# A change to a kernel

A Trainium2 kernel in raw Bass. Each change is traced through the code before it is run; then its result is given, and at the end why.

## The inputs

From the reference program:

~~~python
D_MODEL = 1024
BATCH = 1
SEQ = 1024
DEPTH = 1
DEC_BATCH = 1
DEC_SEQ = 32
PAST_LEN = 256
CHUNK = 64
N_META = 16
A_HEADS = 8
A_KV_HEADS = 2
A_GROUP = A_HEADS // A_KV_HEADS
A_HEAD_DIM = 64
A_Q = A_HEADS * A_HEAD_DIM
A_KV = A_KV_HEADS * A_HEAD_DIM
IDX_HEADS = 8
IDX_DIM = 64
IDX_Q = IDX_HEADS * IDX_DIM
TOPK_MAX = 256
Q_BLOCK = 128
B_HEADS = 4
B_KEY_DIM = 128
B_VAL_DIM = 128
B_KW = B_HEADS * B_KEY_DIM
B_WIDTH = B_HEADS * B_VAL_DIM
REC_BLOCK = 16
D_FF = 2816
ALPHA = (2.0 * DEPTH) ** 0.25
BETA = (8.0 * DEPTH) ** -0.25
LN_EPS = 1e-5
RMS_EPS = 1e-6
NEG_INF = -1e30
IN_SPLIT = (A_Q, A_KV, A_KV, IDX_Q, IDX_DIM, IDX_HEADS, B_KW, B_KW, B_WIDTH, B_WIDTH, D_MODEL, D_MODEL)
IN_TOTAL = A_Q + 2 * A_KV + IDX_Q + IDX_DIM + IDX_HEADS + 2 * B_KW + 2 * B_WIDTH + 2 * D_MODEL
kernel_name = 'hybrid_dsa_hgrn2_streaming_step'
_drawn_inputs = setup_inputs
def setup_inputs(seed: int = 0) -> dict:
    key = jax.random.key(seed)
    ks = iter(jax.random.split(key, 64))
    def nrm(shape, scale=1.0):
        return jax.random.normal(next(ks), shape, jnp.float32) * scale
    din = D_MODEL ** -0.5
    in_scales = (din, din, din * BETA, din, din, din, din, din, din * BETA, din, din, din)
    w_in = jnp.concatenate([nrm((DEPTH, D_MODEL, n), s) for n, s in zip(IN_SPLIT, in_scales)], axis=-1)
    return {
        'x_prompt': nrm((BATCH, SEQ, D_MODEL)),
        'x_sample': nrm((DEC_BATCH, DEC_SEQ, D_MODEL)),
        'cache_k': nrm((DEPTH, DEC_BATCH, PAST_LEN, A_KV_HEADS, A_HEAD_DIM)),
        'cache_v': nrm((DEPTH, DEC_BATCH, PAST_LEN, A_KV_HEADS, A_HEAD_DIM), BETA),
        'cache_kidx': nrm((DEPTH, DEC_BATCH, PAST_LEN, IDX_DIM)),
        'state_hgrn': nrm((DEPTH, DEC_BATCH, B_HEADS, B_KEY_DIM, B_VAL_DIM), 0.5),
        'meta': nrm((N_META, D_MODEL)),
        'ln1_g': 1.0 + nrm((DEPTH, D_MODEL), 0.02),
        'ln1_b': nrm((DEPTH, D_MODEL), 0.02),
        'ffn1_wg': nrm((DEPTH, D_MODEL, D_FF), din),
        'ffn1_wu': nrm((DEPTH, D_MODEL, D_FF), din),
        'ffn1_wd': nrm((DEPTH, D_FF, D_MODEL), (D_FF ** -0.5) * BETA),
        'w_in': w_in,
        'lb_param': nrm((DEPTH + 1, B_KW), 0.1),
        'g_norm': 1.0 + nrm((DEPTH, B_HEADS, B_VAL_DIM), 0.02),
        'w_a_proj': nrm((DEPTH, A_Q, D_MODEL), (A_Q ** -0.5) * BETA),
        'w_b_proj': nrm((DEPTH, B_WIDTH, D_MODEL), (B_WIDTH ** -0.5) * BETA),
        'w_out': nrm((DEPTH, D_MODEL, D_MODEL), din * BETA),
        'ln2_g': 1.0 + nrm((DEPTH, D_MODEL), 0.02),
        'ln2_b': nrm((DEPTH, D_MODEL), 0.02),
        'ffn2_wg': nrm((DEPTH, D_MODEL, D_FF), din),
        'ffn2_wu': nrm((DEPTH, D_MODEL, D_FF), din),
        'ffn2_wd': nrm((DEPTH, D_FF, D_MODEL), (D_FF ** -0.5) * BETA),
        'ln3_g': 1.0 + nrm((DEPTH, D_MODEL), 0.02),
        'ln3_b': nrm((DEPTH, D_MODEL), 0.02),
    }
def setup_inputs(seed=0):
    import zlib
    import numpy as np
    out = dict(_drawn_inputs(seed))
    spreads = {}
    factors = {'cache_k': 5.162,
     'cache_v': 3.524,
     'cache_kidx': 3.097,
     'state_hgrn': 3.796,
     'g_norm': 33.451,
     'ln2_g': 7.743,
     'ln2_b': 16.633,
     'ln3_g': 22.963,
     'ln3_b': 23.809}
    for name, (base, spread) in spreads.items():
        noise = np.random.default_rng([zlib.crc32(name.encode()), seed]).standard_normal(out[name].shape)
        drawn = base * np.exp(spread * noise) if base else spread * noise
        out[name] = __import__('jax').numpy.asarray(drawn.astype(out[name].dtype))
    for name, factor in factors.items():
        out[name] = (out[name] * factor).astype(out[name].dtype)
    return out
~~~

## The kernel

This version passes the check below. Parts that the changes do not touch are left out, as marked.

~~~python
import math
from contextlib import ExitStack
import concourse.bass as bass
from concourse import mybir
F32 = mybir.dt.float32
F32R = mybir.dt.float32r
BF16 = mybir.dt.bfloat16
I32 = mybir.dt.int32
ALU = mybir.AluOpType
ACT = mybir.ActivationFunctionType
AX = mybir.AxisListType
P = 128
D = 1024
KD = D // P
N_META, SEQ, DEC, PAST = 16, 1024, 32, 256
LP = N_META + SEQ
T = LP + DEC
# ... lines 18 to 25 left out
HEADS, DH = 8, 64
# ... lines 27 to 31 left out
BH, DK = 4, 128
RB = 80
NRB = LP // RB
# ... lines 35 to 50 left out
class Core:
    IDENT, Y, H_HI, H_LO = 0, 512, 34816, 69120
    UP_RAW, UP_HI, UP_LO, DN_RAW, DN_HI, DN_LO = 103424, 119808, 136192, 152576, 160768, 168960
    HID_HI, HID_LO, GATE, PROD, NORM, SPARE, END = 177152, 185728, 194304, 197376, 200448, 210304, 212832
    SCORE, KK, RQ, AK, AV, DIST0 = 119808, 160768, 177920, 195072, 199360, 203648
# ... lines 56 to 66 left out
    def at(self, offset, name, shape, dtype=F32):
        return self.nc.alloc_sbuf_tensor_at(name, shape, dtype, offset=BASE + offset)
    def ps(self, stack, name, shape):
        return stack.enter_context(self.nc.psum_tensor(name, shape, F32))
# ... lines 71 to 75 left out
        at = self.next
# ... lines 77 to 80 left out
    t0, n = TT[tile]
    a, b = max(t0, r0), min(t0 + n, r1)
    return (a - t0, b - a, a - r0) if b > a else None
def store_rows(eng, rows, prompt, sample, signal):
    full = LP // P
    rest = LP - full * P
    eng.dma_start(prompt[0:full * P, :].rearrange("(n p) m -> p n m", p=P), rows[:, 0:full, :]).then_inc(signal, 16)
    eng.dma_start(prompt[full * P:LP, :], rows[0:rest, full, :]).then_inc(signal, 16)
    eng.dma_start(sample, rows[rest:rest + DEC, full, :]).then_inc(signal, 16)
    return 48
class Load:
    SLOT = [0, 1, 0, 1, 0, 1, 0, 0, 0]
    BEFORE = {2: 0, 3: 1, 4: 2, 5: 3, 6: 4, 7: 6, 8: 7}
    def __init__(self, c, dram):
# ... lines 95 to 97 left out
        with ExitStack() as st:
            c.ps(st, "ld_others", [P, 4 * 512])
            self.psT = [c.ps(st, f"ld_ps{i}", [P, KD * P]) for i in (1, 0)][::-1]
# ... lines 101 to 103 left out
    def load(self, sp, t):
        for name, r0, r1 in (("meta", 0, N_META), ("x_prompt", N_META, LP), ("x_sample", LP, T)):
# ... lines 106 to 108 left out
    def identity(self, pool):
# ... lines 110 to 112 left out
        pool.affine_select(out=ident[:], in_=ident[:], compare_op=ALU.not_equal, fill=1.0, base=0,
                           pattern=[[-1, P]], channel_multiplier=1).then_inc(self.ident_ready, 1)
    def turn(self, pe, t):
        t0, n = TT[t]
        if t == 0:
            pe.wait_ge(self.ident_ready, 2)
        pe.wait_ge(self.x_in[t], 16 * sum(bool(token_rows(t, *r)) for r in ((0, N_META), (N_META, LP), (LP, T))))
# ... lines 120 to 129 left out
        t0, n = TT[t]
# ... lines 131 to 135 left out
    def rests(self, dve, t):
        dve.wait_ge(self.hi_done, t + 1)
        dve.wait_ge(self.y_done, t + 1)
        dve.tensor_tensor(self.cols(self.c.h_lo, t), self.cols(self.c.y, t), self.cols(self.c.h_hi, t).bitcast(F32),
                          ALU.subtract).then_inc(self.lo_done, 1)
class Norm:
# ... lines 142 to 157 left out
        t0, w = CHUNKS[n]
        return t[:, k0:k1, t0:t0 + w]
    def bank(self, n):
        return self.banks[n % 2][:, 0:CHUNKS[n][1]]
    def mean(self, pe, n):
# ... lines 163 to 165 left out
        for k in range(KD):
            mm = pe.matmul(self.bank(n), self.ones[:], self.cols(self.c.y, n, k, k + 1)[:, 0, :], start=k == 0, stop=k == KD - 1)
        mm.then_inc(self.mean_mm, 1)
    def variance(self, pe, n):
        pe.wait_ge(self.centred, 2 * n + 2)
        for p in range(4):
            x = 4 * n + p
            pe.wait_ge(self.sq_done, x + 1)
            for i in range(2):
                mm = pe.matmul(self.bank(n), self.ones[:], self.sq[:, x % 2, i, 0:CHUNKS[n][1]],
# ... lines 176 to 187 left out
    def deviation(self, act, n):
# ... lines 189 to 193 left out
        act.activation(self.sd[:, 0:CHUNKS[n][1]], self.bank(n), ACT.Sqrt, bias=self.eps[:]).then_inc(self.sd_done, 1)
    def heads(self, act, n):
        for q in range(2):
            act.wait_ge(self.scaled, 2 * n + q + 1)
            for k in range(4 * q, 4 * q + 4):
                y = self.cols(self.c.y, n, k, k + 1)
                act.activation(y, y, ACT.Identity, bias=self.beta[:, k:k + 1],
                               scale=self.gamma[:, k:k + 1]).then_inc(self.shifted, 1)
            act.wait_ge(self.shifted, KD * n + 4 * q + 4)
            act.activation(self.cols(self.c.h_hi, n, 4 * q, 4 * q + 4), self.cols(self.c.y, n, 4 * q, 4 * q + 4),
                           ACT.Copy).then_inc(self.hi_done, 1)
# ... lines 205 to 207 left out
    def rests(self, dve, n):
        for q in range(2):
            dve.wait_ge(self.hi_done, 2 * n + q + 1)
            dve.tensor_tensor(self.cols(self.c.h_lo, n, 4 * q, 4 * q + 4), self.cols(self.c.y, n, 4 * q, 4 * q + 4),
                              self.cols(self.c.h_hi, n, 4 * q, 4 * q + 4).bitcast(F32), ALU.subtract).then_inc(self.lo_done, 1)
    def centre(self, dve, n):
        dve.wait_ge(self.mean_mm, n + 1)
        w = CHUNKS[n][1]
        for q in range(2):
            y = self.cols(self.c.y, n, 4 * q, 4 * q + 4)
            dve.tensor_tensor(y, y, self.bank(n).unsqueeze(1).broadcast_to([P, 4, w]), ALU.subtract).then_inc(self.centred, 1)
# ... lines 219 to 228 left out
class Ffn:
# ... lines 230 to 232 left out
    def __init__(self, c, st, dram, name):
# ... lines 234 to 237 left out
        at = lambda o, n, s, d=F32: c.at(o, f"{name}_{n}", s, d)
# ... lines 239 to 241 left out
        self.up_lo = at(c.UP_LO, "up_lo", [P, 2, 2, KD, P], F32R)
# ... lines 243 to 246 left out
        ps = [c.ps(st, f"{name}_ps{'gu'[m]}{i}", [P, 512]) for i in range(3) for m in range(2)]
        self.ps_gate, self.ps_up = ps[0::2], ps[1::2]
        self.ps_dn = [c.ps(st, f"{name}_psd{i}", [P, 512]) for i in range(2)]
# ... lines 250 to 255 left out
    def load_up_first(self, sp, j):
        for i, w in enumerate((self.wg, self.wu)):
# ... lines 258 to 311 left out
    def up_half(self, pe, x, j, n, m, banks=3):
        t0, w = CHUNKS[n]
        ps = (self.ps_gate, self.ps_up)[m][x % banks]
        for k in range(KD):
            mm = product3(pe, ps[:, 0:w], self.up_hi[:, j, m, k, :], self.up_lo[:, j, m, k, :],
# ... lines 317 to 330 left out
        t0, w = CHUNKS[n]
# ... lines 332 to 356 left out
        t0, w = CHUNKS[n]
# ... lines 358 to 371 left out
        t0, w = CHUNKS[n]
# ... lines 373 to 390 left out
def front(c, block, dram, st):
# ... lines 392 to 454 left out
    def _(act):
# ... lines 456 to 478 left out
        norm.heads(act, 0)
    @block.vector
    def _(dve):
        for t in range(3):
            ld.rests(dve, t)
        f.rest_up(dve, 0, 0)
        f.rest_up(dve, 0, 1)
        for k, j, n in f.BY_CHUNK:
# ... lines 487 to 489 left out
            if k < 2:
                for t in range(3 * k + 3, 3 * k + 6):
                    ld.rests(dve, t)
# ... lines 493 to 508 left out
class LastNorm:
# ... lines 510 to 513 left out
    def __init__(self, c, dram, name):
# ... lines 515 to 524 left out
        with ExitStack() as st:
            pairs = [c.ps(st, f"{name}_psA{i}", [P, D]) for i in range(3)]
# ... lines 527 to 531 left out
    def stored(self, tile):
        R = self.ROWS
        return sum(bool(token_rows(t, *r)) for t in range(tile % R, tile + 1, R) for r in ((N_META, LP), (LP, T)))
# ... lines 535 to 537 left out
    def stores(self, sp):
        R = self.ROWS
        for t in range(self.NT):
            sp.wait_ge(self.shifted, t + 1)
            for dst, r0, r1 in ((self.dram["y_prompt"], N_META, LP), (self.dram["y_sample"], LP, T)):
# ... lines 543 to 548 left out
        t0, n = TT[t]
# ... lines 550 to 614 left out
QUERY_COLS = [(0, LP, DEC), (DEC, N_META, SEQ)]
class QueryStack:
    def __init__(self, c, name, stack, pairs):
        self.stack, self.pairs = stack, pairs
        self.hi_done, self.lo_done, self.crossed = (c.sem(f"{name}_{n}") for n in ("qhi", "qlo", "qx"))
    def parts(self, n, tile):
        for i, head in enumerate(self.pairs[n]):
            here, there = (slice(0, DH), slice(DH, P)) if i == 0 else (slice(DH, P), slice(0, DH))
            for at, t0, w in QUERY_COLS:
                yield here, there, head, slice(at, at + w), tile[here, t0:t0 + w]
    def heads(self, act, n, tile):
        for here, _, head, cols, q in self.parts(n, tile):
            act.activation(self.stack[here, head, cols], q, ACT.Copy).then_inc(self.hi_done, 1)
    def rests(self, dve, n, tile):
        for i, (here, _, head, cols, q) in enumerate(self.parts(n, tile)):
            dve.wait_ge(self.hi_done, 4 * n + i + 1)
            dve.tensor_tensor(q, q, self.stack[here, head, cols].bitcast(F32), ALU.subtract).then_inc(self.lo_done, 1)
        for i, (_, there, head, cols, q) in enumerate(self.parts(n, tile)):
            dve.wait_ge(self.lo_done, 4 * n + i + 1)
            dve.tensor_copy(self.stack[there, head, cols], q).then_inc(self.crossed, 1)
def product_stacked(pe, out, queries, k_hi, k_lo):
    pe.matmul(out, queries, k_hi, start=True, stop=False)
    return pe.matmul(out, queries, k_lo, start=False, stop=True)
class Projection:
    FIRST = 4
    def __init__(self, c, name, w, tiles, ps):
        self.c, self.w, self.tiles, self.banks = c, w.rearrange("(k p) m -> p k m", p=P), tiles, len(ps)
# ... lines 642 to 647 left out
        self.ps = ps
        self.loaded = [c.sem(f"{name}_loaded{i}") for i in range(2)]
        self.hi_done, self.lo_done, self.mm, self.drained = (
            c.sem(f"{name}_{n}") for n in ("hi_done", "lo_done", "mm", "drained"))
        F = self.FIRST
        order = [(n, i) for i in range(3) for n in range(F)] + [(n, i) for n in range(F, len(tiles)) for i in range(3)]
        self.at = {x: k for k, x in enumerate(order)}
# ... lines 655 to 657 left out
        for col, m, at in self.tiles[n]:
# ... lines 659 to 672 left out
    def multiply(self, pe, n, i):
        t0, w = CHUNKS[i]
        m = self.at[n, i]
        pe.wait_ge(self.lo_done, n + 1)
        if m >= self.banks:
            pe.wait_ge(self.drained, m - self.banks + 1)
        for k in range(KD):
            mm = product3(pe, self.ps[m % self.banks][:, 0:w], self.hi[self.buffer(n)][:, k, :], self.lo[self.buffer(n)][:, k, :],
                          self.c.h_hi[:, k, t0:t0 + w], self.c.h_lo[:, k, t0:t0 + w], k == 0, k == KD - 1)
        mm.then_inc(self.mm, 1)
    def drain(self, act, n, i, outs, func=ACT.Copy, scale=1.0):
        t0, w = CHUNKS[i]
        m = self.at[n, i]
        act.wait_ge(self.mm, m + 1)
        act.activation(outs[:, t0:t0 + w], self.ps[m % self.banks][:, 0:w], func, scale=scale).then_inc(self.drained, 1)
# ... lines 688 to 690 left out
    at, out = 0, {}
# ... lines 692 to 699 left out
PROJECTED = ([("iq", j) for j in range(4)] + [("ik", 0)] + [("f", j) for j in range(4)] + [("rq", j) for j in range(4)]
# ... lines 701 to 703 left out
COLUMN = {"iq": C_IQ, "ik": C_IK, "f": C_BF, "rq": C_BQ, "ak": C_AK, "av": C_AV, "ga": C_GA, "gb": C_GB, "bi": C_BI, "bg": C_BG}
# ... lines 705 to 718 left out
class Decay:
# ... lines 720 to 737 left out
    def per_block(self, t):
        return t[:, 0:LP].rearrange("p (n t) -> p n t", t=RB)
# ... lines 740 to 743 left out
    def constants(self, pool):
# ... lines 745 to 749 left out
        pool.memset(keep[:, LP:LP + 1], 0.0).then_inc(self.cst, 1)
        pool.affine_select(out=causal[:], in_=causal[:], compare_op=ALU.is_ge, fill=0.0, base=0,
                           pattern=[[1, RB]], channel_multiplier=-1).then_inc(self.cst, 1)
# ... lines 753 to 769 left out
        h, t0 = self.quarters[n % self.NQ]
# ... lines 771 to 781 left out
    def sums(self, dve, h):
        fx, kk, rest, d, g = self.fx, self.kk, self.rest, self.d, self.g
        b_mid, b_end, NRT = self.b_mid, self.b_end, self.NRT
        base = 7 * h
# ... lines 786 to 792 left out
        dve.wait_ge(d, base + 2)
        rows = self.per_block(fx[:, h, :])
        for out, a, b in ((b_mid, RB // 2, LP + DEC // 2), (b_end, RB - 1, T - 1)):
            dve.tensor_copy(out[:, h, 0:NRB], rows[:, :, a]).then_inc(d, 1)
            dve.tensor_copy(out[:, h, NRB:NRT], fx[:, h, b:b + 1]).then_inc(d, 1)
        dve.wait_ge(d, base + 6)
        dve.tensor_scalar(fx[:, h, LP:T], fx[:, h, LP:T], b_mid[:, h, NRB:NRT], None, ALU.subtract).then_inc(d, 1)
        dve.wait_ge(d, base + 7)
        dve.tensor_tensor(rows, rows, b_mid[:, h, 0:NRB].unsqueeze(2).broadcast_to([P, NRB, RB]),
                          ALU.subtract).then_inc(self.scanned, 1)
        if h == BH - 1:
            base = 7 * BH
            dve.tensor_tensor(g[:, :, 0:NRT], b_end[:], b_mid[:], ALU.subtract).then_inc(d, 1)
            dve.tensor_copy(g[:, :, NRT:NRT + 1], b_mid[:, :, NRB:NRT]).then_inc(d, 1)
            dve.wait_ge(d, base + 2)
            dve.tensor_tensor(g[:, :, 0:NRB - 1], g[:, :, 0:NRB - 1], b_mid[:, :, 1:NRB], ALU.add).then_inc(self.g_done, 1)
    def scale_quarter(self, dve, n):
        h, t0 = self.quarters[n % self.NQ]
# ... lines 811 to 813 left out
class Recurrence:
# ... lines 815 to 828 left out
    def span(self, m):
        return (m * RB, RB) if m < NRB else (LP, DEC)
# ... lines 831 to 840 left out
        t0, w = self.span(n)
# ... lines 842 to 847 left out
        t0, w = self.span(n)
# ... lines 849 to 853 left out
        t0, w = self.span(n)
# ... lines 855 to 861 left out
        t0, w = self.span(n)
# ... lines 863 to 869 left out
        t0, w = self.span(n)
# ... lines 871 to 885 left out
    def keep_turned(self, act, n, dst, done, turned):
        t0, w = self.span(n)
# ... lines 888 to 891 left out
        act.activation(dst[0:w, n % 2, :], self.ps_kv[0:w, :], ACT.Copy).then_inc(done, 1)
    def sample_state_grown(self, dve):
        by_head = self.by_head
        dve.wait_ge(self.st_in, 16)
        dve.memset(self.state[:, 0], 0.0).then_inc(self.zero_done, 1)
        dve.tensor_tensor(by_head(self.sample_state[:]), by_head(self.sample_state[:]),
                          self.g[:, :, self.NRT:self.NRT + 1].broadcast_to([P, BH, DK]), ALU.mult).then_inc(self.st_done, 1)
    def mask(self, dve, n):
        t0, w = self.span(n)
        dve.wait_ge(self.att_mm, n + 1)
        if n >= 2:
            dve.wait_ge(self.out_mm, n - 1)
        dst = self.att[0:w, n % 2, 0:BH * w]
        dve.tensor_scalar(dst, self.ps_ao[0:w, 0:BH * w], 1e30, -1e30, ALU.min, ALU.max).then_inc(self.bounded, 1)
        dve.wait_ge(self.bounded, n + 1)
        dve.tensor_tensor(self.by_head(dst), self.by_head(dst),
                          self.causal[0:w, 0:w].unsqueeze(1).broadcast_to([w, BH, w]), ALU.mult).then_inc(self.att_done, 1)
    def add(self, dve, n):
        by_head = self.by_head
        dve.wait_ge(self.st_mm, n + 1)
        dve.wait_ge(self.st_done, n + 1)
        if n == 0:
            dve.wait_ge(self.zero_done, 1)
        dve.tensor_tensor(self.grown_state[:], self.state[:, n % 2] if n < NRB else self.sample_state[:], self.ps_u[:],
                          ALU.add).then_inc(self.sum_done, 1)
        dve.wait_ge(self.sum_done, n + 1)
        if n >= 1:
            dve.wait_ge(self.out_mm, n)
        dve.tensor_tensor(by_head(self.state[:, 1 - n % 2]), by_head(self.grown_state[:]),
                          self.g[:, :, n:n + 1].broadcast_to([P, BH, DK]), ALU.mult).then_inc(self.st_done, 1)
    def keep_out(self, dve, n):
        t0, w = self.span(n)
        dve.wait_ge(self.out_mm, n + 1)
# ... lines 925 to 931 stand in the diff
    NI, NTL = 5, len(tiles)
    FIRST_BI = PROJECTED.index(("bi", 0))
# ... lines 934 to 939 stand in the diff
    banks = [c.ps(st, f"{n}", [P, 512]) for n in ("ixp_ps0", "ixp_ps1", "ixp_ps2", "ixp_ps3", "ix_ps0", "ix_ps1", "ix_ps2", "ix_misc")]
    pr = Projection(c, "ixp", dram["w_in"], tiles, banks[0:4])
    ps_s, ps_misc = banks[4:7], banks[7]
    low = Region(c, 139328, c.DN_RAW)
    scratch, dist = low.take("ix_scratch", [P, 2 * LP]), low.take("ix_dist", [P, LP])
    relu = scratch[:, 0:3 * 512].rearrange("p (n k) -> p n k", n=3)
    run = scratch[:, 0:LP]
    eq = scratch[:, LP:2 * LP].bitcast(BF16).rearrange("p (n k) -> p n k", n=2)
    high = Region(c, 204224, c.NORM + 9728)
    ks_t = high.take("ix_ks_t", [P, NS])
    ks_hi, ks_lo = high.take("ix_ks_hi", [P, NS], F32R), high.take("ix_ks_lo", [P, NS], F32R)
    spare = Region(c, c.SPARE, c.END)
    kidx_rows, wi = spare.take("ix_kidx_rows", [P, 2, P]), spare.take("ix_wi", [P, NB + 1, 8])
    qscale, cnt = spare.take("ix_qscale", [P, 4]), spare.take("ix_cnt", [P, NB])
    u, flip, trial, take = (spare.take(f"ix_{n}", [P, NB], I32) for n in ("u", "flip", "trial", "take"))
    bit_i, bit_f = spare.take("ix_bit_i", [P, 1], I32), spare.take("ix_bit_f", [P, 1])
    need = spare.take("ix_need", [P, NB])
    k_hi, k_lo = c.k_hi, c.k_lo
    stage = c.at(c.STAGE, "ix_stage", [P, 2, T])
    dc = c.decay = Decay(c, dram, spare)
    c.ka_hi, c.ka_lo = c.at(c.Y, "ka_hi", [P, 2, LP], F32R), c.at(c.Y + 8 * LP, "ka_lo", [P, 2, LP], F32R)
    c.k_tok, c.v_tok = c.at(c.K_TOK, "k_tok", [P, len(TT), P]), c.at(c.V_TOK, "v_tok", [P, len(TT), P])
    halves = (slice(0, DH), slice(DH, P))
    by_tokens = [(src, dst, TT[t:t + 4], t) for src, dst in ((c.ak, c.k_tok), (c.av, c.v_tok)) for t in range(0, len(TT), 4)]
    ka_hi_done, ka_lo_done, tok_mm, tok_done, tok_out = (sem(n) for n in ("kahi", "kalo", "tok_mm", "tok", "tok_out"))
    queries = QueryStack(c, "ix", c.q_stack, [(2 * j, 2 * j + 1) for j in range(4)])
    k_hi_done, k_lo_done, ks_hi_done, ks_lo_done = (sem(n) for n in ("khi", "klo", "kshi", "kslo"))
    ki_turned, ki_done, ki_out = sem("ki_turned"), sem("ki_done"), sem("ki_out")
    kidx_in, wi_turned, wi_done, kidx_mm, ks_done, k_crossed = (
        sem(n) for n in ("kidx_in", "wi_mm", "wi", "kidx_mm", "ks", "kx"))
    s_mm, relu_done, acc_done = sem("s_mm"), sem("relu"), sem("acc")
    qs_set, dist_set, d = sem("qs"), sem("dist"), sem("d")
    spilled, late_spilled = [sem(f"spilled{i}") for i in range(3)], [sem(f"late_spilled{i}") for i in range(2)]
    searched = sem("searched")
    h_out = [sem(f"h_out{i}") for i in range(3)]
    units = []
    for b in list(range(1, NB)) + ["s"]:
        for h in range(HEADS):
# ... lines 978 to 984 stand in the diff
    order = tail_order()
    blocks = [(n, b, QB) for n, b in enumerate(range(1, NB))] + [(NB - 1, "s", DEC)]
    def scores(b, rows):
        at, keys = SCORE_AT[b]
        return c.score[0:rows, at:at + keys]
    @block.sync
    def _(sp):
        norm.load(sp, dram)
        sp.wait_ge(f.up_lo_done, 2 * GROUPS)
        pr.load(sp, 0)
        pr.load(sp, 1)
        for half in range(2):
            sp.dma_start(kidx_rows[:, :, half * DH:(half + 1) * DH],
                         dram["cache_kidx"].rearrange("(n p) d -> p n d", p=P)).then_inc(kidx_in, 16)
        pr.load(sp, 2)
        pr.load(sp, 3)
        for n in range(3):
# ... lines 1002 to 1013 stand in the diff
        n_out = store_rows(sp, c.k_tok, dram["new_k_p"], dram["new_k_s"], tok_out)
        n_out += store_rows(sp, c.v_tok, dram["new_v_p"], dram["new_v_s"], tok_out)
        sp.wait_ge(tok_out, n_out)
    @block.gpsimd
    def _(pool):
        pr.split_lo(pool, 0)
# ... lines 1020 to 1027 stand in the diff
            pr.split_lo(pool, n)
    @block.tensor
    def _(pe):
        norm.ready(pe, 0)
        pe.wait_ge(f.prod_done, 6 * GROUPS)
        pr.multiply(pe, 0, 0)
        norm.variance(pe, 1)
        pr.multiply(pe, 1, 0)
        pe.wait_ge(f.y_done, 24 * GROUPS)
        norm.mean(pe, 2)
        pr.multiply(pe, 2, 0)
        pr.multiply(pe, 3, 0)
        norm.variance(pe, 2)
        for i in (1, 2):
            norm.ready(pe, i)
            for n in range(pr.FIRST):
                pr.multiply(pe, n, i)
        for n in range(pr.FIRST, NI):
            for i in range(3):
                pr.multiply(pe, n, i)
        pe.wait_ge(kidx_in, 32)
        for n in range(2):
            mm = pe.transpose(ps_misc[:, P * (n + 1):P * (n + 2)], kidx_rows[:, n, :], c.ident[:])
        mm.then_inc(kidx_mm, 1)
        pr.wait_drained(pe, NI - 1)
        for b in list(range(1, NB)) + ["s"]:
# ... lines 1054 to 1059 stand in the diff
                              c.ident[0:DH, 0:DH])
        mm.then_inc(ki_turned, 1)
        pe.wait_ge(queries.crossed, 16)
        pe.wait_ge(k_crossed, 2)
        pe.wait_ge(ks_lo_done, 1)
        pe.wait_ge(wi_done, 2)
        pe.wait_ge(ki_done, len(TT))
        for n, (b, h, k0, w) in enumerate(units):
            if n >= 3:
                pe.wait_ge(relu_done, n - 2)
            at, hi, lo = (0, ks_hi, ks_lo) if b == "s" else (DEC + QB * b, k_hi, k_lo)
            product_stacked(pe, ps_s[n % 3][:, 0:w], c.q_stack[:, h, at:at + QB], hi[:, k0:k0 + w],
# ... lines 1072 to 1078 stand in the diff
            if what == "P":
                pr.multiply(pe, FIRST_STEP + n // 3, n % 3)
            elif what == "t":
                src, dst, tiles, t = by_tokens[n]
                if n >= 3:
                    pe.wait_ge(tok_done, n - 2)
                for i, (t0, m) in enumerate(tiles):
                    mm = pe.transpose(ps_s[n % 3][0:m, i * P:(i + 1) * P], src[:, t0:t0 + m], c.ident[:])
                mm.then_inc(tok_mm, 1)
    @block.scalar
    def _(act):
        act.wait_ge(f.up_lo_done, 2 * GROUPS)
        pr.split_hi(act, 0)
        pr.split_hi(act, 1)
        norm.squares(act, 1)
        norm.deviation(act, 1)
        act.wait_ge(f.up_mm, 6 * GROUPS)
        pr.split_hi(act, 2)
        pr.split_hi(act, 3)
        norm.heads(act, 1)
        norm.squares(act, 2)
# ... lines 1100 to 1111 stand in the diff
            if n == 4:
# ... lines 1113 to 1120 stand in the diff
            if kind == "f":
                pr.drain(act, n, i, c.y[:, j, :])
            elif kind in ("ak", "av"):
                pr.drain(act, n, i, c.ak if kind == "ak" else c.av)
            elif kind == "rq":
                pr.drain(act, n, i, c.rq[:, j, :], ACT.Silu)
            elif kind == "bi":
                if i == 0:
                    x = (j - 1) % 3
                    if j >= 1:
                        act.wait_ge(spilled[x], 16 * len(range(x, FIRST_SPILL[1] - FIRST_SPILL[0], 3)))
                pr.drain(act, n, i, c.y[:, 4 + j, :])
            else:
                late = n >= FIRST_SPILL[2]
                m = n - FIRST_SPILL[2 if late else 0]
                out = stage[:, m % 2, :] if late else c.y[:, 5 + m % 3, :]
                sent = late_spilled[m % 2] if late else spilled[m % 3]
                if i == 0:
                    if late and m == 0:
                        act.wait_ge(searched, 1)
                    if not late and m == 0:
                        act.wait_ge(ki_out, 48)
                        act.wait_ge(qs_set, 8)
                    if m >= (2 if late else 3):
                        act.wait_ge(sent, 16 * (m // (2 if late else 3)))
                if kind == "aq":
                    pr.drain(act, n, i, out, scale=qscale[:, j:j + 1])
                else:
                    pr.drain(act, n, i, out, ACT.Silu if kind == "bg" else ACT.Sigmoid)
                if i == 2:
                    pr.wait_drained(act, n)
# ... lines 1152 to 1157 stand in the diff
            act.wait_ge(s_mm, n + 1)
            if n >= 3:
                act.wait_ge(acc_done, n - 2)
# ... lines 1161 to 1167 stand in the diff
                dc.decay(act, s_mm, len(units))
        for what, n in order:
            if what == "P":
                drain(FIRST_STEP + n // 3, n % 3)
            elif what == "e":
                dc.grow_quarter(act, n)
            elif what == "G":
                dc.grow_blocks(act)
            elif what == "K":
                act.wait_ge(dc.scaled, 2 * dc.NQ)
                for g in range(2):
                    act.activation(c.ka_hi[halves[g], g, :], c.ak[halves[g], 0:LP], ACT.Copy).then_inc(ka_hi_done, 1)
        for i in range(3):
            act.wait_ge(spilled[i], 16 * len(range(i, FIRST_SPILL[1] - FIRST_SPILL[0], 3)))
        for i in range(2):
            act.wait_ge(late_spilled[i], 16 * len(range(i, NTL - FIRST_SPILL[2], 2)))
    @block.vector
    def _(dve):
        norm.rests(dve, 0)
        norm.scale(dve, 1)
        norm.centre(dve, 2)
        norm.rests(dve, 1)
# ... lines 1190 to 1196 stand in the diff
        dve.tensor_copy(ks_t[0:DH, PAST:NS], ik[:, LP:T]).then_inc(ks_done, 1)
        dve.tensor_copy(ks_t[DH:P, PAST:NS], ik[:, LP:T]).then_inc(ks_done, 1)
        dve.wait_ge(k_hi_done, 1)
        dve.tensor_tensor(k_lo[0:DH], ik, k_hi[0:DH].bitcast(F32), ALU.subtract).then_inc(k_lo_done, 1)
        dve.tensor_copy(k_hi[DH:P], k_hi[0:DH]).then_inc(k_crossed, 1)
        dve.wait_ge(k_lo_done, 1)
        dve.tensor_copy(k_lo[DH:P], k_lo[0:DH]).then_inc(k_crossed, 1)
        dve.wait_ge(ks_done, 3)
        dve.tensor_copy(ks_hi[:], ks_t[:]).then_inc(ks_hi_done, 1)
        dve.wait_ge(ks_hi_done, 1)
        dve.tensor_tensor(ks_lo[:], ks_t[:], ks_hi[:].bitcast(F32), ALU.subtract).then_inc(ks_lo_done, 1)
        dve.wait_ge(wi_turned, 1)
        scale = DH ** -0.5 * HEADS ** -0.5
        turned = ps_s[2][:].rearrange("p (b x) -> p b x", x=DH)
        dve.tensor_scalar(wi[:, 1:NB, :], turned[:, 0:NB - 1, 0:HEADS], scale, None, ALU.mult).then_inc(wi_done, 1)
        dve.tensor_scalar(wi[0:DEC, NB, :], turned[0:DEC, NB - 1, 0:HEADS], scale, None, ALU.mult).then_inc(wi_done, 1)
        dve.wait_ge(ki_turned, 1)
        for t, (t0, n) in enumerate(TT):
            bank = pr.ps[3] if t < 8 else ps_misc
            dve.tensor_copy(ki_tok[0:n, t, :], bank[0:n, t % 8 * DH:(t % 8 + 1) * DH]).then_inc(ki_done, 1)
        dve.wait_ge(wi_done, 2)
        for n, (b, h, k0, w) in enumerate(units):
            m, col = (DEC, NB) if b == "s" else (QB, b)
            at = SCORE_AT[b][0] + k0
            acc = c.score[0:m, at:at + w]
            dve.wait_ge(relu_done, n + 1)
            if h == 0:
                dve.tensor_scalar(acc, relu[0:m, n % 3, 0:w], wi[0:m, col, 0:1], None, ALU.mult).then_inc(acc_done, 1)
            else:
                dve.wait_ge(acc_done, index[(b, h - 1, k0)] + 1)
                dve.scalar_tensor_tensor(out=acc, in0=relu[0:m, n % 3, 0:w], scalar=wi[0:m, col, h:h + 1],
                                         in1=acc, op0=ALU.mult, op1=ALU.add).then_inc(acc_done, 1)
        dve.wait_ge(acc_done, len(units))
        for b in range(1, NB):
            end = sum(SCORE_AT[b])
            dve.memset(c.score[0:64, end - 64:end], LOW).then_inc(acc_done, 1)
        for j in range(4):
            dve.memset(qscale[0:64, j:j + 1], 0.125 * 2.0 ** (j + 1)).then_inc(qs_set, 1)
            dve.memset(qscale[64:P, j:j + 1], 0.125 * 2.0 ** (j + 5)).then_inc(qs_set, 1)
        done = [0]
        def step(ins):
            done[0] += 1
            ins.then_inc(d, 1)
        def settled():
            dve.wait_ge(d, done[0])
        dc.bounds(dve)
        dve.wait_ge(dist_set, 1)
        step(dve.tensor_copy(dist[:], dist[:].bitcast(I32)))
        settled()
        step(dve.tensor_scalar(run, dist[:], -1.0, None, ALU.mult))
        settled()
        step(dve.tensor_tensor(dist[:], dist[:], run, ALU.max))
        settled()
        step(dve.tensor_scalar(dist[0:64, LP - 64:LP], dist[0:64, LP - 64:LP], FAR, None, ALU.add))
        settled()
        step(dve.tensor_copy(c.dist0[:], dist[:, LP - keys_of(0):]))
# ... lines 1253 to 1256 left out
        def count(threshold, op):
            for n, b, rows in blocks:
# ... lines 1259 to 1261 left out
                if n >= 2:
                    dve.wait_ge(d, done[0] - 1)
# ... lines 1264 to 1273 left out
        base = done[0]
        per = 3 + len(blocks) + 2
        with dve.Fori(0, 31) as r:
            at = base
# ... lines 1278 to 1295 left out
        done[0] = base + 31 * per
# ... lines 1297 to 1303 left out
        for n, b, rows in blocks:
# ... lines 1305 to 1307 left out
            z0 = LP - P - PAST if b == "s" else LP - P - N_META - QB * b
# ... lines 1309 to 1318 left out
            step(dve.scalar_tensor_tensor(out=s, in0=r_, scalar=FAR, in1=dist[0:rows, z0:z0 + keys],
# ... lines 1320 to 1324 left out
        for what, n in order:
            if what == "e":
                dc.scale_quarter(dve, n)
            elif what == "K":
                for g in range(2):
                    here, there = halves[g], halves[1 - g]
                    dve.wait_ge(ka_hi_done, g + 1)
                    dve.tensor_tensor(c.ka_lo[here, g, :], c.ak[here, 0:LP], c.ka_hi[here, g, :].bitcast(F32),
                                      ALU.subtract).then_inc(ka_lo_done, 1)
                    dve.tensor_copy(c.ka_hi[there, g, :], c.ka_hi[here, g, :])
                    dve.wait_ge(ka_lo_done, g + 1)
                    dve.tensor_copy(c.ka_lo[there, g, :], c.ka_lo[here, g, :])
            elif what == "t":
                src, dst, tiles, t = by_tokens[n]
                dve.wait_ge(tok_mm, n + 1)
                full = sum(m == P for _, m in tiles)
                if full:
                    ins = dve.tensor_copy(dst[:, t:t + full, :], ps_s[n % 3][:, 0:full * P].rearrange("p (t m) -> p t m", m=P))
                if full < len(tiles):
                    m = tiles[full][1]
                    ins = dve.tensor_copy(dst[0:m, t + full, :], ps_s[n % 3][0:m, full * P:(full + 1) * P])
                ins.then_inc(tok_done, 1)
LOOK = 2
REC_SHARE, NORM_SHARE = 0.62, 0.92
def pass_order(att_blocks, n_rec):
    units = att_blocks * HEADS
    att = [("S", n) for n in range(LOOK)]
    for n in range(units + 1):
        if n + LOOK < units:
            att.append(("S", n + LOOK))
            if (n + LOOK) % HEADS == 3 and (n + LOOK) // HEADS + 1 < att_blocks:
                att.append(("Q", (n + LOOK) // HEADS + 1))
        if n < units:
            att.append(("T", n))
        if n >= 1:
            att.append(("V", n - 1))
            if (n - 1) % HEADS == 1 and n > HEADS:
                att.append(("X", (n - 1) // HEADS - 1))
    att.append(("X", att_blocks - 1))
    rec = [("k", 0), ("v", 0), ("u", 0)]
    for m in range(n_rec):
# ... lines 1366 to 1372 stand in the diff
            out.append(rec[done])
            done += 1
        while done == len(rec) and normed < len(norm) * min(1, (i / len(att) - REC_SHARE) / (NORM_SHARE - REC_SHARE)):
            out.append(norm[normed])
            normed += 1
    return out
def act_order(order):
    out, held = [], []
    for part in order:
        if part[0] == "S" and part[1] >= LOOK:
            held.append(part)
        else:
            out.append(part)
            if part[0] == "T":
                out += held
                held = []
    return out
def mixers(c, dram):
    nc = c.nc
    NT = len(TT)
    blocks = []
    for b in [0, 1, "meta", "s"] + list(range(2, NB)):
        if b == 0:
            blocks.append((N_META, QB, keys_of(0), True, c.dist0[:]))
        elif b == "meta":
            blocks.append((0, N_META, N_META, True, c.dist0[0:N_META, N_META:2 * N_META]))
        else:
            at, keys = SCORE_AT[b]
            if b == "s":
                blocks.append((LP, DEC, keys, False, c.score[0:DEC, at:at + keys]))
            else:
                blocks.append((N_META + QB * b, QB, keys, True, c.score[:, at:at + keys]))
    units = [(b, h) for b in range(len(blocks)) for h in range(HEADS)]
    order = pass_order(len(blocks), Recurrence.NRT)
# ... lines 1407 to 1420 left out
    with ExitStack() as st:
# ... lines 1422 to 1432 left out
        halves = (slice(0, DH), slice(DH, P))
        qhi_done, qlo_done, crossed, khi_done, klo_done, k_crossed = (
            sem(n) for n in ("qhi", "qlo", "qx", "khi", "klo", "kx"))
        prob = sb("prob", [P, LOOK + 1, LP])
# ... lines 1437 to 1439 left out
        o_tok = sb("o_tok", [P, HEADS * DH])
        ps_s = [c.ps(st, f"mx_s{i}", [P, 512]) for i in range(2)]
        ps_t = [c.ps(st, f"mx_t{i}", [P, 512]) for i in range(2)]
        ps_o = c.ps(st, "mx_o", [P, 512])
# ... lines 1444 to 1450 left out
        ps_n = [c.ps(st, f"mx_n{i}", [P, 512]) for i in range(3)]
# ... lines 1452 to 1455 left out
        prep = [(c.av[:, LP:T], cv_tok[0:DEC, 2, :], DEC)]
        prep += [(ck_tok[:, n, :], ks_t[:, n * P:(n + 1) * P], P) for n in range(2)]
        Q1 = N_META + 2 * QB
        with nc.Block() as block:
            @block.sync
            def _(sp):
                r.load_state(sp)
                for part, spans in enumerate(((0, Q1), (LP, T), (Q1, LP))):
# ... lines 1464 to 1477 left out
            def _(pe):
                def cache():
                    pe.wait_ge(cache_in, 32)
                    for m, (src, dst, rows) in enumerate(prep):
# ... lines 1482 to 1484 left out
                def scores(n):
# ... lines 1486 to 1488 left out
                    if h == 0:
                        pe.wait_ge(crossed, 2 * b + 2)
                        if not prompt:
                            pe.wait_ge(k_crossed, 4)
                    for i, (k0, w) in enumerate(pieces(keys)):
# ... lines 1494 to 1498 left out
                def turn(n):
# ... lines 1500 to 1505 left out
                    for j, k in enumerate(range(0, tiles, 4)):
# ... lines 1507 to 1514 left out
                def values(n):
# ... lines 1516 to 1521 left out
                    kv = slice(DH * (h // 4), DH * (h // 4) + DH)
                    for i in range(tiles):
# ... lines 1524 to 1526 left out
                        mm = pe.matmul(ps_o[0:m, h * DH:(h + 1) * DH], prob_t[0:r, n % 2, i, 0:m], vt[0:r, i, kv],
# ... lines 1528 to 1537 left out
                for what, n in order:
# ... lines 1539 to 1558 left out
                    elif what == "n":
# ... lines 1560 to 1564 left out
                        for i, (t0, w) in enumerate(CHUNKS):
# ... lines 1566 to 1570 left out
            def _(act):
# ... lines 1572 to 1588 left out
                def keep_turned(n):
# ... lines 1590 to 1592 left out
                    for j, k in enumerate(range(0, tiles, 4)):
# ... lines 1594 to 1606 left out
                for what, n in act_order(order):
# ... lines 1608 to 1611 left out
                    elif what == "q":
                        for i, (t0, w) in enumerate(CHUNKS):
# ... lines 1614 to 1618 left out
                    elif what == "Q":
# ... lines 1620 to 1634 left out
                    elif what == "n":
                        for i, (t0, w) in enumerate(CHUNKS):
# ... lines 1637 to 1641 left out
            def _(dve):
                r.sample_state_grown(dve)
                def stack_rests(b):
# ... lines 1645 to 1650 left out
                    for g_ in range(2):
                        dve.wait_ge(qlo_done, 2 * b + g_ + 1)
                        dve.tensor_copy(stack[halves[1 - g_], b % 2, 4 * g_:4 * g_ + 4, 0:m],
                                        c.aq[halves[g_], :, q0:q0 + m]).then_inc(crossed, 1)
# ... lines 1655 to 1662 left out
                def peaks(n):
# ... lines 1664 to 1667 left out
                        dve.wait_ge(t_mm, turn_at["T", n - LOOK - 1] + ((keys_tiles(n - LOOK - 1) + 3) // 4))
                    if n >= 2:
                        dve.wait_ge(bias_done, n - 1)
                    for i, (k0, w) in enumerate(parts):
# ... lines 1672 to 1682 left out
                def outputs(b):
# ... lines 1684 to 1691 left out
                    dve.tensor_tensor(o_tok[0:m, :].rearrange("p (h d) -> p h d", h=HEADS),
                                      ps_o[0:m, :].rearrange("p (h d) -> p h d", h=HEADS),
                                      inv[0:m, :].unsqueeze(2).broadcast_to([m, HEADS, DH]), ALU.mult).then_inc(otok_done, 1)
                for what, n in order:
                    if what == "c":
                        for m, (src, dst, rows) in enumerate(prep):
                            dve.wait_ge(kv_mm, m + 1)
                            dve.tensor_copy(dst, ps_t[m % 2][0:rows, 0:P]).then_inc(kv_done, 1)
                        dve.tensor_copy(ks_t[:, PAST:NS], c.ak[:, LP:T]).then_inc(kv_done, 1)
# ... lines 1701 to 1706 left out
                    elif what == "Q":
# ... lines 1708 to 1729 left out
def back(c, block, dram, st):
# ... lines 1731 to 1733 left out
    at = lambda o, n, s, d=F32: c.at(o, f"mo_{n}", s, d)
# ... lines 1735 to 1738 left out
    up_hi, up_lo = at(c.UP_LO, "up_hi", [P, 2, KD, P], F32R), at(c.UP_LO + 8192, "up_lo", [P, 2, KD, P], F32R)
    mix_hi, mix_lo = at(c.DN_HI, "mix_hi", [P, 2, 2, CW], F32R), at(c.DN_HI + 6144, "mix_lo", [P, 2, 2, CW], F32R)
    dn_hi, dn_lo = at(177920, "dn_hi", [P, 2, KD, P], F32R), at(177920 + 8192, "dn_lo", [P, 2, KD, P], F32R)
    sig = [[at(o, f"sig{t}{g}", [P, T]) for g, o in enumerate(os)]
           for t, os in enumerate(((c.UP_HI, c.UP_HI + 4288), (c.UP_HI + 8576, c.DN_HI + 12288)))]
    pa, pb = at(c.GATE, "pa", [P, CW]), at(c.GATE + 1536, "pb", [P, CW])
    with ExitStack() as own:
        ps = [[c.ps(own, f"mo_ps{n}{i}", [P, 512]) for i in range(2)] for n in "ab"]
        ps_dn = [c.ps(own, f"mo_psd{i}", [P, 512]) for i in range(4)]
# ... lines 1748 to 1796 left out
    def _(act):
# ... lines 1798 to 1809 left out
        for n, (t0, w) in enumerate(CHUNKS):
# ... lines 1811 to 1823 left out
        norm.heads(act, 0)
# ... lines 1825 to 1831 left out
        norm.heads(act, 1)
        norm.deviation(act, 2)
        f.silu(act, 0, 1, 0, first=True)
        norm.heads(act, 2)
# ... lines 1836 to 1883 left out
    def _(pe):
        def up(i, x):
# ... lines 1886 to 1890 left out
            for g in range(2):
# ... lines 1892 to 1895 left out
                for q in range(4):
                    mm = product3(pe, ps[g][x % 2][:, 0:w], up_hi[:, j, 4 * g + q, :], up_lo[:, j, 4 * g + q, :],
# ... lines 1898 to 1965 left out
    def _(dve):
        def mix(i, x):
# ... lines 1968 to 1975 left out
            for g, dst in ((0, pa), (1, pb)):
                dve.wait_ge(up_mm, at + 1)
                dve.tensor_tensor(dst[:, 0:w], sig[j][g][:, t0:t0 + w], ps[g][x % 2][:, 0:w],
# ... lines 1979 to 2002 left out
        for n, (t0, w) in enumerate(CHUNKS):
# ... lines 2004 to 2009 left out
        for i in range(PAIRS):
# ... lines 2011 to 2021 left out
            if i == PAIRS - 1:
                norm.centre(dve, 1)
                norm.rests(dve, 0)
# ... lines 2025 to 2028 left out
        norm.rests(dve, 1)
        norm.scale(dve, 2)
        f.hidden(dve, 0, 1, 1, 0, first=True)
        norm.rests(dve, 2)
# ... lines 2033 to 2073 left out
_FLAT = {"cache_k": (PAST, P), "cache_v": (PAST, P), "cache_kidx": (PAST, DH)}
_OUTS = [("y_prompt", (SEQ, D), (1, SEQ, D)), ("y_sample", (DEC, D), (1, DEC, D)),
         ("new_k_p", (LP, P), (1, 1, LP, 2, DH)), ("new_v_p", (LP, P), (1, 1, LP, 2, DH)),
         ("new_kidx_p", (LP, DH), (1, 1, LP, DH)), ("new_state_p", (BH, DK, DK), (1, 1, BH, DK, DK)),
         ("new_k_s", (DEC, P), (1, 1, DEC, 2, DH)), ("new_v_s", (DEC, P), (1, 1, DEC, 2, DH)),
         ("new_kidx_s", (DEC, DH), (1, 1, DEC, DH)), ("new_state_s", (BH, DK, DK), (1, 1, BH, DK, DK))]
# ... lines 2080 to 2100 left out
~~~

## The check

Each version is built for the chip and then run in the instruction-level simulator with its race detector on. The run must end, and the outputs must be finite and agree with the reference within bounds. A version can fail by a data race, a semaphore race, a deadlock, NaN or inf, wrong values, a read of memory that it has not written, or a refusal by the build. The simulator fills memory that was never written with NaN and refuses most reads of bytes that still belong to an earlier tile. The race detector takes semaphore waits and drains, with what follows from them, as order. Queue order serves between TensorE's matmuls and transposes, except in the row-tile case below; on another engine it does not order a compute instruction's write after an earlier compute instruction's read, whatever the distance. It also counts as data races, when nothing orders them, two engines on one PSUM bank and 32-partition quadrant, reads included; two matmuls from different row tiles of one tiling mode into one bank and quadrant; and two Pool instructions in which different Q7 cores both read or both write the same 16 partitions, the cores being counted from each operand's start partition. A wait on an engine's compute instruction covers its earlier compute instructions. Most reads of SBUF or PSUM bytes last written under another tensor's name are refused, padding included.

## Change 1, to the kernel above

~~~diff
--- before.py
+++ after.py
@@ -925,7 +925,7 @@
         dve.tensor_copy(self.rq[:, :, t0:t0 + w], self.by_head(self.ps_ao[:, 0:BH * w])).then_inc(self.out_done, 1)
 def index_and_project(c, block, dram, st, f, norm):
     nc = c.nc
-    iq, ik, iw = c.y[:, 0:4, :], c.y[0:DH, 4, :], c.y[DH:P, 4, :]
+    ik, iw = c.y[0:DH, 4, :], c.y[DH:P, 4, :]
     ki_tok = c.y[:, 5, 0:len(TT) * DH].rearrange("p (t d) -> p t d", d=DH)
     tiles = [[(C_AQ + DH * j, DH, 0), (C_AQ + DH * (j + 4), DH, DH)] if kind == "aq" else [(COLUMN[kind] + P * j, P, 0)]
              for kind, j in PROJECTED]
@@ -934,6 +934,7 @@
     c.q_stack = c.at(c.KK, "q_stack", [P, HEADS, QCOLS], F32R)
     c.k_hi, c.k_lo = c.at(c.AK, "k_hi", [P, T], F32R), c.at(c.AV, "k_lo", [P, T], F32R)
     c.aq, c.rq = c.at(c.AQ, "aq", [P, 4, T]), c.at(c.RQ, "rq", [P, 4, T])
+    iq = [c.at(o, f"iq{j}", [P, T]) for j, o in enumerate((c.AK, c.UP_LO, c.UP_LO + 4 * T, c.UP_LO + 8 * T))]
     c.ak, c.av = c.at(c.AK, "ak", [P, T]), c.at(c.AV, "av", [P, T])
     c.score, c.dist0 = c.at(c.SCORE, "score", [P, SCORE_COLS]), c.at(c.DIST0, "dist0", [P, keys_of(0)])
     sem = lambda n: c.sem(f"ix_{n}")
@@ -978,7 +979,7 @@
             units += [(b, h, k0, w) for k0, w in pieces(SCORE_AT[b][1])]
     EARLY = 9
     gap = len(units) // EARLY
-    early = {gap * (j + 1) - 1: (NI + j // 3, j % 3) for j in range(EARLY)}
+    early = {gap * (j + 1) - 1: (NI + 1 + j // 3, j % 3) for j in range(EARLY)}
     index = {x[:3]: n for n, x in enumerate(units)}
     FIRST_SPILL = [PROJECTED.index(x) for x in (("aq", 0), ("bi", 0), ("gb", 3))]
     FIRST_STEP = NTL - STEP_TILES
@@ -1002,12 +1003,12 @@
             t0, w = CHUNKS[n]
             sp.wait_ge(norm.shifted, KD * (n + 1))
             sp.dma_start(c.y_spill[:, :, t0:t0 + w], c.y[:, :, t0:t0 + w]).then_inc(h_out[n], 16)
-        for n in range(4, NI + 3):
+        for n in range(4, NI + 4):
             pr.load(sp, n)
         sp.wait_ge(ki_done, len(TT))
         n_out = store_rows(sp, ki_tok, dram["new_kidx_p"], dram["new_kidx_s"], ki_out)
         dc.load_bounds(sp)
-        for n in range(NI + 3, NTL):
+        for n in range(NI + 4, NTL):
             pr.load(sp, n)
         sp.wait_ge(ki_out, n_out)
         sp.wait_ge(tok_done, len(by_tokens))
@@ -1020,8 +1021,10 @@
         pr.split_lo(pool, 1)
         pr.split_lo(pool, 2)
         pr.split_lo(pool, 3)
-        pool.iota(dist[:].bitcast(I32), [[-1, LP]], base=LP - P, channel_multiplier=1).then_inc(dist_set, 1)
         for n in range(4, NTL):
+            if n == NI + 2:
+                pool.wait_ge(queries.crossed, 16)
+                pool.iota(dist[:].bitcast(I32), [[-1, LP]], base=LP - P, channel_multiplier=1).then_inc(dist_set, 1)
             if n == NI + 6:
                 pool.wait_ge(s_mm, len(units))
                 dc.constants(pool)
@@ -1054,6 +1057,8 @@
             t0, m, col = (LP, DEC, NB - 1) if b == "s" else (N_META + QB * b, QB, b - 1)
             mm = pe.transpose(ps_s[2][0:m, col * DH:(col + 1) * DH], iw[:, t0:t0 + m], c.ident[DH:P, DH:P])
         mm.then_inc(wi_turned, 1)
+        for i in range(3):
+            pr.multiply(pe, NI, i)
         pe.wait_ge(ks_done, 3)
         for t, (t0, n) in enumerate(TT):
             mm = pe.transpose((pr.ps[3] if t < 8 else ps_misc)[0:n, t % 8 * DH:(t % 8 + 1) * DH], ik[0:DH, t0:t0 + n],
@@ -1072,7 +1077,7 @@
                             lo[:, k0:k0 + w]).then_inc(s_mm, 1)
             if n in early:
                 pr.multiply(pe, *early[n])
-        for n in range(NI + EARLY // 3, FIRST_STEP):
+        for n in range(NI + 1 + EARLY // 3, FIRST_STEP):
             for i in range(3):
                 pr.multiply(pe, n, i)
         for what, n in order:
@@ -1100,12 +1105,12 @@
         norm.deviation(act, 2)
         norm.heads(act, 2)
         for i in range(3):
-            act.wait_ge(h_out[i], 16)
             for n in range(4):
-                pr.drain(act, n, i, iq[:, n, :])
+                pr.drain(act, n, i, iq[n])
         for n in range(NI):
             if n >= 4:
                 for i in range(3):
+                    act.wait_ge(h_out[i], 16)
                     pr.drain(act, n, i, c.y[:, 4, :])
             if n < 2:
                 pr.split_hi(act, n + 4)
@@ -1113,8 +1118,9 @@
                 pr.split_hi(act, n + 2)
             pr.wait_drained(act, n)
             if n < 4:
-                queries.heads(act, n, iq[:, n, :])
+                queries.heads(act, n, iq[n])
             else:
+                act.wait_ge(queries.crossed, 4)
                 act.activation(k_hi[0:DH], ik, ACT.Copy).then_inc(k_hi_done, 1)
         def drain(n, i):
             kind, j = PROJECTED[n]
@@ -1152,6 +1158,8 @@
                     act.dma_start(c.spill[SP[kind] + j], out).then_inc(sent, 16)
             if i == 2 and n + 2 < NTL:
                 pr.split_hi(act, n + 2)
+        for i in range(3):
+            drain(NI, i)
         act.wait_ge(queries.crossed, 16)
         for n, (b, h, k0, w) in enumerate(units):
             m = DEC if b == "s" else QB
@@ -1161,7 +1169,7 @@
             act.activation(relu[0:m, n % 3, 0:w], ps_s[n % 3][0:m, 0:w], ACT.Relu).then_inc(relu_done, 1)
             if n in early:
                 drain(*early[n])
-        for n in range(NI + EARLY // 3, FIRST_STEP):
+        for n in range(NI + 1 + EARLY // 3, FIRST_STEP):
             for i in range(3):
                 drain(n, i)
             if n == NI + 5:
@@ -1190,7 +1198,7 @@
         norm.scale(dve, 2)
         norm.rests(dve, 2)
         for n in range(4):
-            queries.rests(dve, n, iq[:, n, :])
+            queries.rests(dve, n, iq[n])
         dve.wait_ge(kidx_mm, 1)
         dve.tensor_copy(ks_t[:, 0:PAST], ps_misc[:, P:3 * P]).then_inc(ks_done, 1)
         pr.wait_drained(dve, NI - 1)
@@ -1366,7 +1374,7 @@
         rec += [("k", m + 1), ("a", m), ("v", m + 1), ("o", m), ("u", m + 1)] if m + 1 < n_rec else [("a", m), ("o", m)]
     ahead = 8
     norm = [x for h in range(BH) for x in [("q", h), ("n", h)] + [("r", 3 * h + i) for i in range(3)] + [("g", h)]]
-    out, done, normed = [("Q", 0)] + rec[0:ahead] + [("c", 0)], ahead, 0
+    out, done, normed = rec[0:5] + [("Q", 0)] + rec[5:ahead] + [("c", 0)], ahead, 0
     for i, part in enumerate(att):
         out.append(part)
         while done < len(rec) and done - ahead < (len(rec) - ahead) * (i + 1) / (REC_SHARE * len(att)):
~~~

### Trace

1. Hunks in the diff's order.
- `index_and_project` head: `iq` is no longer a view of `c.y[:, 0:4, :]`. It becomes four tensors of T = 1072 columns (4288 bytes): `iq0` at `c.AK`, `iq1..3` from `c.UP_LO`.
- `early`: pairs start at tile NI + 1 = 6 instead of 5.
- Sync: the split of `pr.load` moves from 8 to 9.
- Pool: `iota` into `dist` moves from before the loop to n == 7, behind `queries.crossed` 16.
- Tensor: `pr.multiply(pe, NI, i)` for three i is inserted between the `wi_turned` transposes and the `ks_done` wait; the later range starts at NI + 1 + 3 = 9.
- Scalar: the `h_out` wait moves from the iq drains to the drains of tile 4; a wait `queries.crossed` 4 comes before `k_hi`; `drain(NI, i)` is inserted before the `crossed` 16 wait; the later range starts at 9.
- Vector: `queries.rests` takes `iq[n]`.
- `pass_order`: five recurrence parts go ahead of `("Q", 0)`.

2. Placement of `iq`. `iq0` covers 195072 to 199360, which is `k_hi` exactly and stops where `k_lo` (AV) starts. Does `k_hi` overwrite live data? `parts` yields 2 heads × 2 column spans = 4, so `crossed` 4 means all four copies of query tile 0 are finished, and DVE's subtractions precede them. `act.wait_ge(queries.crossed, 4)` stands directly in front of the `k_hi` write, which closes it.

3. `iq1` is 136192–140480, `iq2` 140480–144768, `iq3` 144768–149056. `score` ends at or below 139328, where `ix_scratch` begins; scratch runs to 147648 and `dist` to 151808. Relu writes to scratch follow `act.wait_ge(queries.crossed, 16)`. Score writes wait on `relu_done`, which follows those writes. The `iota` has its own `crossed` 16 wait. All overlaps after the queries are ordered.

4. What held UP_LO before? `up_lo` takes 2·2·8·128·4 = 16384 bytes and is read by the FFN's up matmuls. ACT waits `f.up_mm` 6·GROUPS before `split_hi(act, 2)`, ahead of any iq drain. Where the projection keeps its own hi and lo buffers (lines 642 to 647) is left out, so an overlap with UP_LO cannot be judged from the print. GATE and PROD under `iq0` were consumed before `pe.wait_ge(f.prod_done, 6 * GROUPS)`, which precedes the first multiply and so the first drain.

5. `h_out` wait. Only writes to `c.y` need the spill finished. The first such drain is now tile 4 into `c.y[:, 4, :]`, i = 0, 1, 2, each behind its own `h_out[i]`. By the time of `drain(NI, i)` into `c.y[:, 0, :]` all three have passed. Closed.

6. Pool order and deadlock. Tile 5's lo split comes before n == 7, so `lo_done` 6 is reachable before `crossed` 16. `split_hi(act, 5)` is issued at n = 1 of ACT's NI loop. `crossed` depends on ACT's `heads` for tiles 0 to 3 and on DVE, neither of which needs Pool tile 7. No cycle shows in printed lines. `dist_set` is awaited by DVE only after the units, so the later `iota` meets no earlier reader.

7. Bank use of the inserted multiplies. `order` in `Projection` gives the first four tiles m = 0..11, tile 4 m = 12, 13, 14, and tile 5 m = 15, 16, 17. With `self.banks` = 4, tile 5 writes `pr.ps[3]`, `pr.ps[0]`, `pr.ps[1]`. The entry waits are `drained` ≥ 12, 13, 14. These protect the earlier occupants: m = 11, 12, 13.

8. What follows on PE? After the three multiplies come `pe.wait_ge(ks_done, 3)` and transposes into `pr.ps[3] if t < 8 else ps_misc`. So t = 0 writes `pr.ps[3][0:n, 0:64]`, t = 7 columns 448 to 512, and t = 8 goes to `ps_misc`. Bank 3 at that moment holds m = 15, the result of tile 5 chunk 0. Must its drain be complete? That needs `drained` ≥ 16.

9. Candidates for such a wait. `multiply(NI, 2)` gives `drained` ≥ 14. `pr.wait_drained(pe, NI - 1)` stands earlier and covers tile 4, count 15. `ks_done` 3 comes from DVE: one copy after `kidx_mm`, two after `pr.wait_drained(dve, NI - 1)`, again count 15. No ACT instruction after the tile 4 drains lies on that path. DVE's k_hi wait comes after the ks_done copies and does not feed count 3.

10. The reader is `drain(NI, 0)`: ACT waits `mm` ≥ 16, then reads `pr.ps[3][:, 0:w]` and increments `drained` to 16. It is issued after the `k_hi` copy, which itself waits `crossed` 4. The transposes need neither. PE can therefore overwrite bank 3 before or while ACT reads it. The Trainium skill's PSUM page says hardware neither arbitrates nor stalls such a pair in one bank and quadrant, so a semaphore is required.

11. Could a later wait on PE rescue it? `pe.wait_ge(queries.crossed, 16)` and `pe.wait_ge(ki_done, len(TT))` come after the transposes, too late. Before the change tile 5 ran inside the units loop, behind that `ki_done` wait, and bank 3 was free for the transposes. Finding: an unordered PE write against an ACT read of bank 3, on all four quadrants, since n reaches 128 rows.

12. The overwritten bank would also put key-index values into the decay input `c.y[:, 0, :]`, so wrong values could follow; the race is the earlier event. DVE's `ki_done` copies also read bank 3, beside ACT's drain, with no mutual order: a second pair on the same bank.

13. Remaining places. `early` covers tiles 6, 7, 8 and the trailing loop starts at 9, so no tile is skipped or repeated. Its first multiply, m = 18, waits `drained` 15 and uses bank 2. `pass_order` moves k0, v0, u0, k1, a0 ahead of Q0; the dispatch lines are left out and are not judged.

14. Weighing: the `iq` aliasing is well guarded. The dropped condition is the drain of m = 15 ahead of the key-index transposes, and no printed wait supplies it. It holds on every schedule, because the detector looks for order. The forecast is a data race on PSUM bank `pr.ps[3]` between TensorE's transposes and ScalarE's drain.

Verdict before the run: it fails with a data race (chance of passing: 4 in 100).

### Result

The version failed with a data race.

~~~text
PsumBankConflict: PSUM bank conflict (core 0): PE WRITE(ixp_ps3) and the earlier Activation READ(ixp_ps3) both use PSUM bank 3, partitions 0-31, and nothing orders them: the earlier instruction is Activation instruction #202 and engine PE is only synchronized with Activation instructions through #199.
Prior Instruction I-6587 : ACT Activation wait:S[ixp_mm]>=16 out=[dt.float32@y_50_set:[[8576, 128], [1, 384]]] in=[dt.float32@ixp_ps3_set:[[512, 128], [1, 384]], 0, 1, 0] func=ActivationFunctionType.Copy  update:S[ixp_drained]++1
Current Instruction I-3197 :  PE Matmult wait:S[ix_ks]>=3 out=[dt.float32@ixp_ps3_set:[[512, 128], [1, 64]]] in=[dt.float32@ident_49_set:[[128, 64], [1, 64]], dt.float32@y_50_set+4288:[[8576, 64], [1, 128]]] start_tensor_calc=True stop_tensor_calc=True is_transpose=True tile_size=(64, 128) tile_position=(0, 0) 
~~~

## Trying a fix

Steps 8 to 11 found it: Activation #202 is the drain of m = 15 (`ixp_mm` >= 16), PE is ordered only through #199, and `ks_done` 3 adds nothing. PE needs `drained` 16 before the transposes; waiting there keeps all three multiplies early.

~~~diff
--- before.py
+++ after.py
@@ -1061,4 +1061,5 @@
             pr.multiply(pe, NI, i)
         pe.wait_ge(ks_done, 3)
+        pe.wait_ge(pr.drained, pr.at[NI, 0] + 1)
         for t, (t0, n) in enumerate(TT):
             mm = pe.transpose((pr.ps[3] if t < 8 else ps_misc)[0:n, t % 8 * DH:(t % 8 + 1) * DH], ik[0:DH, t0:t0 + n],
~~~

`pr.at[NI, 0]` is 15, so PE waits for 16 drains, and DVE's reads follow through `ki_turned`. No cycle shows: ACT reaches that drain after `crossed` 4, which needs only query tile 0. Tile 6 reuses bank 3 at m = 19, behind `ki_done`. Left-out projection buffers and the reordered `pass_order` dispatch remain the main risk; a pass is likely. Chance of passing: 82 in 100.

The patched version passed the check.

The run confirms that ordering the transposes behind the drain of m = 15 is enough for the check; the patched version was not run on a chip. The patch cures the fault, and DVE's copies follow that drain through `ki_turned`. All the key-index transposes now wait for `drain(NI, 0)` and so for the `k_hi` copy in front of it. Those into `pr.ps[3]` need that order; only the one for t = 8, into `ps_misc`, waits without need. The likely on the left-out projection buffers and `pass_order` dispatch was a guess, and those hunks were never run alone.

## Why change 1 failed

The rule is the check's own: two engines on one PSUM bank and quadrant need order, reads included. On hardware the collision raises `PSUM_COLLISION`, and an early transpose would also overwrite the tile 5 result, so a chip could give the error and wrong data too. Before the change, the key-index transposes found bank 3 already drained, and `ki_done` held tile 5's multiplies back until DVE had read them.

The trace in hindsight. Steps 7 to 10 decided it, with one slip: step 10 says that the transposes need neither the `k_hi` copy nor `crossed` 4, but DVE issues all the `crossed` copies ahead of the last `ks_done` copies, so `ks_done` 3 brings `crossed` 16 with it. The `k_hi` copy and the drain after it are off that path, and the finding stands. Step 12's second pair, DVE's `ki_done` copies beside the same drain, was real in the failing version; in the patched version those copies come after the drain by way of PE. Step 3's end of `score` was inferred from where `ix_scratch` begins; steps 4 and 13 left the projection's buffers and the mixer's dispatch open as unprinted. Step 4 also took GATE and PROD as consumed before the `f.prod_done` wait, which no printed line shows. The patched version keeps those hunks, so its pass settles these doubts for the check only.

To carry over. When a multiply into rotating PSUM banks is moved earlier, compute which bank each moved chunk takes and check that every later direct use of the same bank and quadrant is ordered, by a wait or a chain of waits, after that chunk's own drain, not just after the drains before it.
